# A change to a kernel

A Trainium2 kernel in Tile. Each change is traced through the code before it is run; then its result is given, and at the end why.

## The inputs

From the reference program:

~~~python
D_MODEL = 1024
BATCH = 1
SEQ = 128
DEPTH = 2
DEC_BATCH = 1
DEC_SEQ = 256
PAST_LEN = 128
GRID_W = 64
N_MIXERS = 2
N_REC = (DEPTH + 1) // 2
N_ATT = DEPTH // 2
HEAD_DIM = 128
N_HEADS = D_MODEL // HEAD_DIM
N_KV_HEADS = 2
GROUP = N_HEADS // N_KV_HEADS
QKV_DIM = (N_HEADS + 2 * N_KV_HEADS) * HEAD_DIM
ROPE_THETA = 10000.0
Q_BLOCK = 128
D_RNN = D_MODEL
LRU_BLOCKS = 16
LRU_BLOCK_W = D_RNN // LRU_BLOCKS
CONV_W = 4
LRU_C = 8.0
D_FF = 2816
N_SUB = 3
EPS = 1e-6
kernel_name = "hybrid_rglru_gqa_prefix_diffusion_step"
F32 = jnp.float32
_drawn_inputs = setup_inputs
def setup_inputs(seed: int = 0) -> dict:
    key = jax.random.key(seed)
    ks = jax.random.split(key, 26)
    def nrm(k, shape, s):
        return jax.random.normal(k, shape, F32) * s
    u = jax.random.uniform(ks[15], (N_REC, 2, D_RNN), F32, minval=0.9, maxval=0.999)
    a0 = u ** (1.0 / LRU_C)
    lam = jnp.log(a0) - jnp.log1p(-a0)
    return {
        "x_prompt": nrm(ks[0], (BATCH, SEQ, D_MODEL), 1.0),
        "x_sample": nrm(ks[1], (DEC_BATCH, DEC_SEQ, D_MODEL), 1.0),
        "c": nrm(ks[2], (DEC_BATCH, D_MODEL), 1.0),
        "state_lru": nrm(ks[3], (DEC_BATCH, N_REC, 2, D_RNN), 0.5),
        "cache_k": nrm(ks[4], (DEC_BATCH, N_ATT, PAST_LEN, N_KV_HEADS, HEAD_DIM), 1.0),
        "cache_v": nrm(ks[5], (DEC_BATCH, N_ATT, PAST_LEN, N_KV_HEADS, HEAD_DIM), 1.0),
        "c_ctx": nrm(ks[6], (D_MODEL,), 1.0),
        "mod_w": nrm(ks[7], (DEPTH, D_MODEL, N_SUB * 3 * D_MODEL), 0.5 * D_MODEL ** -0.5),
        "mod_b": nrm(ks[8], (DEPTH, N_SUB * 3 * D_MODEL), 0.02),
        "norm_g": 1.0 + nrm(ks[9], (DEPTH, N_SUB, D_MODEL), 0.02),
        "ffn_w_gu": nrm(ks[10], (DEPTH, 2, D_MODEL, 2 * D_FF), D_MODEL ** -0.5),
        "ffn_w_down": nrm(ks[11], (DEPTH, 2, D_FF, D_MODEL), D_FF ** -0.5),
        "lru_w_in": nrm(ks[12], (N_REC, D_MODEL, 2 * D_RNN), D_MODEL ** -0.5),
        "lru_conv_w": nrm(ks[13], (N_REC, CONV_W, D_RNN), CONV_W ** -0.5),
        "lru_conv_b": nrm(ks[14], (N_REC, D_RNN), 0.01),
        "lru_gate_w": nrm(ks[16], (N_REC, 2, 2, LRU_BLOCKS, LRU_BLOCK_W, LRU_BLOCK_W), LRU_BLOCK_W ** -0.5),
        "lru_gate_b": nrm(ks[17], (N_REC, 2, 2, D_RNN), 0.01),
        "lru_lambda": lam,
        "lru_w_out": nrm(ks[18], (N_REC, D_RNN, D_MODEL), D_RNN ** -0.5),
        "att_w_qkv": nrm(ks[19], (N_ATT, D_MODEL, QKV_DIM), D_MODEL ** -0.5),
        "att_q_g": 1.0 + nrm(ks[20], (N_ATT, HEAD_DIM), 0.02),
        "att_k_g": 1.0 + nrm(ks[21], (N_ATT, HEAD_DIM), 0.02),
        "att_w_o": nrm(ks[22], (N_ATT, N_HEADS * HEAD_DIM, D_MODEL), (N_HEADS * HEAD_DIM) ** -0.5),
        "final_g": 1.0 + nrm(ks[23], (D_MODEL,), 0.02),
    }
def setup_inputs(seed=0):
    import zlib
    import numpy as np
    out = dict(_drawn_inputs(seed))
    spreads = {}
    factors = {'cache_k': 4.985,
     'cache_v': 3.96,
     'lru_gate_b': 8.0,
     'att_q_g': 8.0,
     'att_k_g': 8.032,
     'final_g': 8.371}
    for name, (base, spread) in spreads.items():
        noise = np.random.default_rng([zlib.crc32(name.encode()), seed]).standard_normal(out[name].shape)
        drawn = base * np.exp(spread * noise) if base else spread * noise
        out[name] = __import__('jax').numpy.asarray(drawn.astype(out[name].dtype))
    for name, factor in factors.items():
        out[name] = (out[name] * factor).astype(out[name].dtype)
    return out
~~~

## The kernel

This version passes the check below. Parts that the changes do not touch are left out, as marked.

~~~python
from contextlib import ExitStack, contextmanager
import concourse.bass as bass
import concourse.tile as tile
from concourse import mybir
from concourse.masks import make_identity
from concourse._compat import with_exitstack
F32 = mybir.dt.float32
F32R = mybir.dt.float32r
I32 = mybir.dt.int32
AF = mybir.ActivationFunctionType
ALU = mybir.AluOpType
AX = mybir.AxisListType
PSUM = bass.MemoryType.PSUM
P = 128
D = 1024
KD = D // P
NP = 128
NS = 256
N = NP + NS
DFF = 2816
KF = DFF // P
HD = 128
NH = 8
NKV = 2
EPS = 1e-6
GP = slice(0, NP)
GS = slice(NP, N)
GRP = (GP, GS)
NB = N + 2
ALL = slice(0, N)
AUG = slice(0, NB)
NTM = 72
LH = 6
LKO = 4
HG = "babababa"
DH = False
XD = True
YD = True
GD = True
# ... lines 40 to 45 stand in the diff
for _n, _c in (("mod_b", 144), ("norm_g", 48), ("conv_w", 32), ("conv_b", 8), ("gate_b", 32), ("lam", 16),
               ("state", 16), ("final_g", 8), ("cvec", 16), ("q_g", 1), ("k_g", 1)):
    SM[_n] = (_o, _c)
    _o += _c
SMC = _o
class Net:
    def __init__(self, ctx, tc, a):
        self.tc, self.nc, self.a = tc, tc.nc, a
        nc = self.nc
        E = ctx.enter_context
        self.res = E(tc.tile_pool(name="res", bufs=1))
        self.wp = E(tc.tile_pool(name="wp", bufs=1))
        self.tp = E(tc.tile_pool(name="tp", bufs=1))
        self.sp = E(tc.tile_pool(name="sp", bufs=4))
        self.mm = E(tc.tile_pool(name="mm", bufs=7, space=PSUM))
        self.mi = E(tc.tile_pool(name="mi", bufs=1, space=PSUM))
        r = self.res
        self.X = r.tile([P, KD, N], F32, name="X")
        self.hh = r.tile([P, KD, NB], F32R, name="hh")
        self.hl = r.tile([P, KD, NB], F32R, name="hl")
        self.ident = r.tile([P, P], F32, name="ident")
        self.ones = r.tile([P, P], F32, name="ones")
        self.small = r.tile([P, SMC], F32, name="small")
# ... lines 69 to 73 left out
                    self.mod[l, s, t] = r.tile([P, KD, 2], F32, name=f"m{l}{s}{t}")
        self.fillq = []
        self.last = {}
    def sm(self, name, lo=0, n=None):
        o, c = SM[name]
        return self.small[:, o + lo:o + lo + (c if n is None else n)]
    @contextmanager
    def phase(self):
# ... lines 82 to 92 stand in the diff
    def bank(self):
        return self.mm.tile([P, 512], F32, tag="b", name="b")
    def misc(self):
        return self.mi.tile([P, 512], F32, tag="m", name="m")
    def weights(self, src, cols, dve=False):
        nc = self.nc
        raw = self.wp.tile([P, 1024], F32, tag="raw", name="raw", bufs=3)
        nc.sync.dma_start(raw[:, :cols], src)
        hi = self.wp.tile([P, 1024], F32R, tag="hi", name="hi", bufs=7)
        lo = self.wp.tile([P, 1024], F32R, tag="lo", name="lo", bufs=7)
        if dve:
            nc.vector.tensor_copy(hi[:, :cols], raw[:, :cols])
        else:
            nc.scalar.activation(hi[:, :cols], raw[:, :cols], AF.Copy)
        nc.vector.tensor_tensor(out=lo[:, :cols], in0=raw[:, :cols], in1=hi[:, :cols].bitcast(F32), op=ALU.subtract)
        return hi, lo
    def split(self, hi, lo, src, dve=False):
        if dve:
            self.nc.vector.tensor_copy(hi, src)
        else:
            self.nc.scalar.activation(hi, src, AF.Copy)
        return self.nc.vector.tensor_tensor(out=lo, in0=src, in1=hi.bitcast(F32), op=ALU.subtract)
    def mm3(self, out, lh, ll, rh, rl, start, stop):
        mm = self.nc.tensor.matmul
        first = mm(out, lhsT=lh, rhs=rh, start=start, stop=False)
        mm(out, lhsT=lh, rhs=rl, start=False, stop=False)
        mm(out, lhsT=ll, rhs=rh, start=False, stop=stop)
        return first
    def mmk(self, out, w, wk, k, cols, start, stop, xh=None, xl=None):
        xh = self.hh if xh is None else xh
        xl = self.hl if xl is None else xl
        c = slice(wk * P, wk * P + P)
        return self.mm3(out, w[0][:, c], w[1][:, c], xh[:, k, cols], xl[:, k, cols], start, stop)
    def mod_pe(self, l, n):
        nc = self.nc
        raw = self.wp.tile([P, 1024], F32, tag="raw", name="raw", bufs=3)
        nc.sync.dma_start(raw, self.a["mod_w"][l, n])
        ps = self.misc()
        for k in range(KD):
# ... lines 132 to 150 stand in the diff
        if prev is not None:
            self.tc.add_manual_dep(ins.ins, prev.ins.name,
                                   mybir.DependencyInfo(mybir.DependencyClass.NoSync, mybir.DependencyReason.DATA),
                                   reason="order")
        self.last[key] = ins
        return ins
    def col2(self, ap, n=KD):
        return ap.rearrange("p (k o) -> p k o", o=1).to_broadcast([P, n, 2])
    def mod_end(self, l, s, t, ks=slice(0, KD)):
        nc = self.nc
        m = self.mod[l, s, t][:, ks, :]
        n = ks.stop - ks.start
        b = self.col2(self.sm("mod_b", l * NTM + (s * 3 + t) * KD + ks.start, n), n)
        if t == 1:
            nc.vector.scalar_tensor_tensor(out=m, in0=m, scalar=1.0, in1=b, op0=ALU.add, op1=ALU.add)
            g = self.col2(self.sm("norm_g", (l * 3 + s) * KD + ks.start, n), n)
            nc.vector.tensor_tensor(out=m, in0=m, in1=g, op=ALU.mult)
        else:
            nc.vector.tensor_tensor(out=m, in0=m, in1=b, op=ALU.add)
            if t == 2 and s != 1:
                nc.vector.tensor_scalar(out=m, in0=m, scalar1=0.5, scalar2=None, op0=ALU.mult)
    def fill(self, n):
# ... lines 173 to 183 stand in the diff
        for _ in range(3):
            nc.vector.scalar_tensor_tensor(out=t, in0=y, scalar=-0.5, in1=y, op0=ALU.mult, op1=ALU.mult)
            nc.vector.tensor_tensor(out=t, in0=t, in1=v, op=ALU.mult)
            nc.vector.scalar_tensor_tensor(out=y, in0=t, scalar=1.5, in1=y, op0=ALU.add, op1=ALU.mult)
        return y
    def diag(self, col):
        d = self.sp.tile([P, P], F32, tag="dg", name="dg", bufs=3)
        self.nc.vector.tensor_scalar(out=d, in0=self.ident, scalar1=col, scalar2=None, op0=ALU.mult)
        return d
    def spread(self, out, y, n, key=None):
        for i in range(n):
            d = self.diag(y[:, i:i + 1])
            m = self.nc.tensor.matmul(out[:, i * P:(i + 1) * P], lhsT=self.ones, rhs=d, start=True, stop=True)
            if key:
                self.chain(key, m)
    def square(self, m):
        nc = self.nc
        if m == 0:
            self.acc = self.tp.tile([P, N], F32, tag="acc", name="acc", bufs=2)
        q = self.acc if m == 0 else self.t()
        nc.scalar.activation(q, self.X[:, m, :], AF.Square)
        if m == KD - 1:
            self.sq = q
        elif m:
            nc.vector.tensor_tensor(out=self.acc, in0=self.acc, in1=q, op=ALU.add)
# ... lines 209 to 211 left out
    def stats(self):
        nc = self.nc
        ps = self.misc()
        st = ps[:, N:]
# ... lines 216 to 220 left out
    def norm_end(self):
        self.spread(self.nps, self.ny, 3, "pe")
        self.R = self.tp.tile([P, N], F32, tag="R", name="R", bufs=2)
        self.nc.scalar.activation(self.R, self.nps[:, :N], AF.Copy)
    def pre(self, l, s, k):
        nc = self.nc
        for g in range(2):
            x, G = self.X[:, k, GRP[g]], self.mod[l, s, 1][:, k, g:g + 1]
            hi = self.hh[:, k, GRP[g]]
            nc.scalar.activation(hi, x, AF.Copy, scale=G)
            nc.vector.scalar_tensor_tensor(out=self.hl[:, k, GRP[g]], in0=x, scalar=G, in1=hi.bitcast(F32),
                                           op0=ALU.mult, op1=ALU.subtract)
    def shift_cols(self, l, s, ks=slice(0, KD)):
        self.split(self.hh[:, ks, N:NB], self.hl[:, ks, N:NB], self.mod[l, s, 0][:, ks, :])
    def hgen(self, l, s, k):
        nc = self.nc
        t = self.t()
        G, B = self.mod[l, s, 1], self.mod[l, s, 0]
        if HG[k] == "b":
# ... lines 240 to 242 left out
            for g in range(2):
                b, hi = B[:, k, g:g + 1], self.hh[:, k, GRP[g]]
# ... lines 245 to 252 left out
    def done(self, nxt, m):
        self.square(m)
        if nxt is None:
            if m == KD - 1:
                self.final()
            return
        if m == 0:
            self.shift_cols(*nxt)
        self.pre(*nxt, m)
    def update(self, l, s, m, b):
        for g in range(2):
            x = self.X[:, m, GRP[g]]
            self.nc.vector.scalar_tensor_tensor(out=x, in0=b[:, GRP[g]], scalar=self.mod[l, s, 2][:, m, g:g + 1], in1=x,
                                                op0=ALU.mult, op1=ALU.add)
    def bias(self, b):
        c = self.sp.tile([P, 2], F32, tag="bc", name="bc", bufs=8)
        self.nc.vector.tensor_copy(c, b[:, N:NB])
        return c
    def head(self, l, s, tiles, evac, ko=KD - 2, at=(6, 13)):
        banks = [self.bank() for _ in tiles]
        n = len(tiles)
        order = [(k, i) for k in range(ko) for i in range(n)]
        order += [(k, i) for i in range(n) for k in range(ko, KD)]
        self.last["pe"] = None
        for j, (k, i) in enumerate(order):
            if j == at[0]:
                self.stats()
            if j == at[1]:
                self.norm_end()
            first = self.mmk(banks[i][:, AUG], tiles[i], k, k, AUG, k == 0, k == KD - 1)
            if j <= at[1]:
                self.chain("pe", first)
        for k in range(ko):
            self.hgen(l, s, k)
        for i in range(n):
            evac(i, banks)
        for k in range(ko, KD):
            self.hgen(l, s, k)
    def plain(self, w):
        b = self.bank()
# ... lines 293 to 305 stand in the diff
            x = self.t()
            nc.scalar.activation(x, bg[:, ALL], AF.Silu)
            nc.vector.tensor_tensor(out=x, in0=x, in1=bu[:, ALL], op=ALU.mult)
            finish(j, x)
        def ev(i, banks):
            if i % 2 == 0:
                return
            bg, bu = banks[i - 1], banks[i]
            x, u = self.t(), self.t()
            cg, cu = self.bias(bg), self.bias(bu)
            nc.vector.tensor_tensor(out=x, in0=bg[:, ALL], in1=self.R, op=ALU.mult)
            nc.vector.tensor_tensor(out=u, in0=bu[:, ALL], in1=self.R, op=ALU.mult)
            for g in range(2):
                nc.scalar.activation(x[:, GRP[g]], x[:, GRP[g]], AF.Silu, bias=cg[:, g:g + 1])
# ... lines 320 to 328 stand in the diff
            evac(j, *b2)
            self.fill(fills[0] * (j + 1 - hp) // (KF - hp) - fills[0] * (j - hp) // (KF - hp))
        for m in range(KD):
            ws = [self.weights(dn[l, f, m, :, c:min(c + 1024, DFF)], min(1024, DFF - c)) for c in range(0, DFF, 1024)]
            b = self.bank()
            for k in range(KF):
                c = slice((k % 8) * P, (k % 8) * P + P)
                w = ws[k // 8]
                self.mm3(b[:, ALL], w[0][:, c], w[1][:, c], hid[:, k, :], hid[:, KF + k, :], k == 0, k == KF - 1)
            self.update(l, s, m, b)
            self.done(nxt, m)
            if m < 2:
                self.fill(fills[1] * (m + 1) // 2 - fills[1] * m // 2)
    def out_proj(self, l, src, xh, xl, nxt, B=KD - 2, ko=4):
        tiles = [self.weights(src[m], D) for m in range(B)]
        banks = [self.bank() for _ in range(B)]
        for k in range(ko):
            for w, b in zip(tiles, banks):
                self.mmk(b[:, ALL], w, k, k, ALL, k == 0, False, xh, xl)
        for m, (w, b) in enumerate(zip(tiles, banks)):
            for k in range(ko, KD):
                self.mmk(b[:, ALL], w, k, k, ALL, False, k == KD - 1, xh, xl)
            self.update(l, 1, m, b)
            self.done(nxt, m)
        for m in range(B, KD):
            w = self.weights(src[m], D)
            b = self.bank()
            for k in range(KD):
                self.mmk(b[:, ALL], w, k, k, ALL, k == 0, k == KD - 1, xh, xl)
            self.update(l, 1, m, b)
            self.done(nxt, m)
    def lru_prep(self):
        nc = self.nc
        sp = self.res
        n = 16
        lam = self.sm("lam")
        z = sp.tile([P, n], F32, name="lz")
        q = sp.tile([P, n], F32, name="lq")
        u = sp.tile([P, n], F32, name="lu")
        self.cl = sp.tile([P, n], F32, name="lc")
        self.ncl = sp.tile([P, n], F32, name="lnc")
        V = nc.vector
        V.tensor_scalar(out=z, in0=lam, scalar1=-1.0, scalar2=None, op0=ALU.mult)
        V.tensor_tensor(out=q, in0=z, in1=lam, op=ALU.min)
        V.tensor_scalar(out=u, in0=z, scalar1=0.0, scalar2=None, op0=ALU.max)
        nc.scalar.activation(z, q, AF.Exp)
        V.tensor_scalar(out=q, in0=z, scalar1=2.0, scalar2=None, op0=ALU.add)
        V.reciprocal(out=q, in_=q)
        V.tensor_tensor(out=z, in0=z, in1=q, op=ALU.mult)
        V.tensor_tensor(out=q, in0=z, in1=z, op=ALU.mult)
        c = self.cl
        V.tensor_scalar(out=c, in0=q, scalar1=1.0 / 17, scalar2=1.0 / 15, op0=ALU.mult, op1=ALU.add)
        for i in (13, 11, 9, 7, 5, 3, 1):
            V.tensor_tensor(out=c, in0=c, in1=q, op=ALU.mult)
            V.tensor_scalar(out=c, in0=c, scalar1=1.0 / i, scalar2=None, op0=ALU.add)
        V.tensor_tensor(out=c, in0=c, in1=z, op=ALU.mult)
        V.scalar_tensor_tensor(out=c, in0=c, scalar=2.0, in1=u, op0=ALU.mult, op1=ALU.add)
        V.tensor_scalar(out=c, in0=c, scalar1=8.0, scalar2=None, op0=ALU.mult)
        V.tensor_scalar(out=self.ncl, in0=c, scalar1=-1.0, scalar2=None, op0=ALU.mult)
    def lru(self, nxt):
        nc = self.nc
        V, S = nc.vector, nc.scalar
        a = self.a
        T_ = self.ph.tile
# ... lines 393 to 412 left out
        def conv(k, b, raw=False):
# ... lines 414 to 428 left out
        def gates(k):
# ... lines 430 to 433 left out
            for d in range(2):
                for g in range(2):
                    c = slice(((k % 2) * 4 + d * 2 + g) * P, ((k % 2) * 4 + d * 2 + g + 1) * P)
                    ps = self.bank()
# ... lines 438 to 443 left out
        def decay(k):
            for d in range(2):
                L(tt(k, d), rr(k, d), AF.Tanh, scale=self.cl[:, d * KD + k:d * KD + k + 1])
                L(rr(k, d), rr(k, d), AF.Exp, scale=self.ncl[:, d * KD + k:d * KD + k + 1])
            for d in range(2):
                q = self.t(LP)
                S.activation(q, rr(k, d), AF.Square)
                V.scalar_tensor_tensor(out=tt(k, d), in0=q, scalar=1.0, in1=tt(k, d), op0=ALU.add, op1=ALU.mult)
        def drive(k):
            L(pair(ttt, k, 3), pair(ttt, k, 3), AF.Sqrt)
            V.tensor_tensor(out=pair(ixt, k, 4), in0=pair(ixt, k, 4), in1=pair(ttt, k, 3), op=ALU.mult)
        def scan(k):
            h = []
            for d in range(2):
                o = tt(k, d)[:, :N]
                for g in range(2):
                    src = slice(0, NP) if g == 0 else slice(130, LP)
                    A_, U_, O_ = rr(k, d)[:, src], ix(k, d)[:, src], o[:, GRP[g]]
                    if d:
                        A_, U_, O_ = A_[:, ::-1], U_[:, ::-1], O_[:, ::-1]
                    V.tensor_tensor_scan(out=O_, data0=A_, data1=U_,
                                         initial=self.sm("state", d * KD + k, 1) if g else 0.0,
                                         op0=ALU.mult, op1=ALU.add)
                h.append(o)
                col = NP - 1 if d == 0 else 0
                V.tensor_copy(self.nst[:, d * KD + k:d * KD + k + 1], o[:, col:col + 1])
            V.tensor_tensor(out=xct[:, k, :N], in0=h[0], in1=h[1], op=ALU.add)
        def outy(k):
            y = xct[:, k, :N]
            V.tensor_tensor(out=y, in0=y, in1=gy(k), op=ALU.mult)
# ... lines 474 to 479 stand in the diff
        def xb(k):
            conv(k, self.plain(self.weights(w_in[k], D, DH)))
        def yb(k):
            b = self.plain(self.weights(w_in[KD + k], D, DH))
            if GD:
                V.tensor_copy(gy(k), b[:, :N])
            else:
                S.activation(gy(k), b[:, :N], AF.Copy)
# ... lines 488 to 491 left out
        ops = {"M": mods, "x": xb, "y": yb, "g": gates, "G": gelu, "E": decay, "Q": drive, "S": scan, "O": outy}
        for tok in PROG.split():
            for k in tok[1:]:
                ops[tok[0]](int(k))
        nc.sync.dma_start(a["new_state"], self.nst)
        self.out_proj(0, a["lru_w_out"], yh, yl, nxt)
    def attn(self, nxt):
# ... lines 499 to 508 stand in the diff
        oh, ol = take(KD * N), take(KD * N)
        oh = oh.rearrange("p (k n) -> p k n", n=N)
        ol = ol.rearrange("p (k n) -> p k n", n=N)
# ... lines 512 to 517 stand in the diff
        nc.sync.dma_start(cs, a["rope"])
        nc.sync.dma_start(perm, a["perm"])
        nc.sync.dma_start(ck, a["cache"])
# ... lines 521 to 636 stand in the diff
        for k in range(KD):
            y = self.t()
# ... lines 639 to 685 stand in the diff
def kernel(**inputs):
    import numpy as np
    import concourse.bacc as bacc
    from concourse.bass_utils import run_bass_kernel_spmd
    def arr(n):
        return np.asarray(inputs[n])
    def cols(x):
        return x.reshape(-1, P).T
    def wtiles(w):
        k, n = w.shape[-2:]
        w = w.reshape(w.shape[:-2] + (k // P, P, n // P, P))
        nd = w.ndim
        w = w.transpose(tuple(range(nd - 4)) + (nd - 2, nd - 3, nd - 4, nd - 1))
        return np.ascontiguousarray(w.reshape(w.shape[:-2] + (k,)))
    h = {}
    x = np.concatenate([arr("x_prompt")[0], arr("x_sample")[0]], axis=0)
    h["x"] = np.ascontiguousarray(x.T.reshape(KD, P, N).transpose(1, 0, 2))
    cv = np.stack([arr("c_ctx"), arr("c")[0]], axis=0)
    h["cv"] = np.ascontiguousarray(cv)
    parts = {
# ... lines 706 to 708 left out
        "cvec": cv.reshape(2, KD, P).transpose(2, 1, 0).reshape(P, 2 * KD),
        "q_g": cols(arr("att_q_g")), "k_g": cols(arr("att_k_g")),
    }
    h["small"] = np.ascontiguousarray(np.concatenate([parts[n] for n in SM], axis=1))
    mw = arr("mod_w")
    mod = np.ascontiguousarray(mw.transpose(0, 2, 1).reshape(2, NTM, P, D))
    mod[0, :KD] = wtiles(mw[0, :, :D])
    mod[0, 7 * KD:8 * KD] = wtiles(mw[0, :, 7 * D:8 * D])
    h["mod_w"] = mod
    h["gu"] = wtiles(arr("ffn_w_gu"))
# ... lines 719 to 727 left out
    wq = arr("att_w_qkv")[0]
    h["w_qkv"] = wtiles(wq[:, :10 * P])
    h["w_v"] = np.ascontiguousarray(wq[:, 10 * P:].reshape(2, 4, P, 2 * P).transpose(0, 2, 1, 3).reshape(2, P, D))
    h["w_o"] = wtiles(arr("att_w_o")[0])
# ... lines 732 to 736 left out
    inv = (np.float32(10000.0) ** (-np.arange(nf, dtype=np.float32) / np.float32(nf))).astype(np.float32)
    rope = np.zeros((P, 2, NS), np.float32)
# ... lines 739 to 746 left out
    perm = np.zeros((P, P), np.float32)
# ... lines 748 to 755 left out
    for n, shape in (("y", (KD, P, N)), ("new_state", (P, 16)), ("new_k", (NKV, P, NP)), ("new_v", (NP, 2 * P))):
# ... lines 757 to 763 left out
    st = np.ascontiguousarray(r["out_new_state"].T).reshape(1, 1, 2, D)
# ... lines 765 to 767 left out
~~~

## The check

Each version is built for the chip and then run in the instruction-level simulator with its race detector on. The run must end, and the outputs must be finite and agree with the reference within bounds. A version can fail by a data race, a semaphore race, a deadlock, NaN or inf, wrong values, a read of memory that it has not written, or a refusal by the build. The simulator fills memory that was never written with NaN and refuses most reads of bytes that still belong to an earlier tile. Tile gives a tile its slot at its first write; tiles of one tag take their slots in the order in which the code first writes them, while other ready work may be reordered; a deadlock over slots is found when the kernel is built.

## Change 1, to the kernel above

~~~diff
--- before.py
+++ after.py
@@ -40,6 +40,10 @@
 PROG = "g0 x6 g1 x7 g2 g3 E012 y0 Q012 y1 S012 M01 g4 y2 g5 M2 y3 E345 M3 y4 Q345 M4 y5 S345 M5 g6 y6 M6 g7 M7 G012345 y7 E67 Q67 S67 O012345 G67 O67"
 RSQRT_MAGIC = 1597463007.0
 SLOT = 392
+AH = 6
+PIN = True
+ADG = True
+APROG = "v006 Tab v106 U01 v206 T23 v068 v168 v268 p4 ja ka c0 jb c1 kb s0 c2 p5 s1 T45 t0 c3 s2 t1 m0 p6 c4 s3 t2 m1 c5 s4 t3 m2 p7 c6 s5 t4 m3 T67 c7 s6 t5 m4 w006 s7 t6 m5 w106 t7 m6 m7 w206 w068 w168 w268 w308 w408 w508 w608 w708"
 LP = 386
 SM = {}
 _o = 0
@@ -82,11 +86,15 @@
         with self.tc.tile_pool(name="ph", bufs=1) as p:
             self.ph = p
             yield
-    def fill_setup(self):
-        nc = self.nc
-        self.sb = self.ph.tile([P, 2, D], F32, name="sb")
-        nc.sync.dma_start(self.sb, self.a["cv"].rearrange("(o v) d -> o v d", o=1).to_broadcast([P, 2, D]))
-        nc.scalar.activation(self.sb, self.sb, AF.Silu)
+    @contextmanager
+    def filling(self):
+        nc = self.nc
+        with self.tc.tile_pool(name="fp", bufs=1) as p:
+            self.fp = p
+            self.sb = p.tile([P, 2, D], F32, name="sb")
+            nc.sync.dma_start(self.sb, self.a["cv"].rearrange("(o v) d -> o v d", o=1).to_broadcast([P, 2, D]))
+            nc.scalar.activation(self.sb, self.sb, AF.Silu)
+            yield
     def t(self, w=N, dt=F32):
         t = self.tp.tile([P, SLOT], dt, tag="t", name="t", bufs=9)
         return t[:, :w]
@@ -132,19 +140,22 @@
             nc.tensor.matmul(ps[:, :2], lhsT=raw[:, k * P:(k + 1) * P], rhs=self.sT[:, k, :], start=k == 0, stop=k == KD - 1)
         st, k = divmod(n, KD)
         nc.vector.tensor_copy(self.mod[l, st // 3, st % 3][:, k, :], ps[:, :2])
-    def mod_col(self, l, n, end=True):
-        nc = self.nc
-        raw = self.ph.tile([P, 1024], F32, tag="mraw", name="mraw", bufs=2)
-        nc.sync.dma_start(raw, self.a["mod_w"][l, n])
+    def mod_dot(self, l, n, raw):
+        nc = self.nc
         st, k = divmod(n, KD)
         m = self.mod[l, st // 3, st % 3]
         for v in range(2):
-            junk = self.ph.tile([P, 1024], F32, tag="junk", name="junk", bufs=1)
+            junk = self.fp.tile([P, 1024], F32, tag="junk", name="junk", bufs=1)
             i = nc.vector.tensor_tensor_reduce(
                 out=junk, in0=raw, in1=self.sb[:, v, :], scale=1.0, scalar=0.0,
                 op0=ALU.mult, op1=ALU.add, accum_out=m[:, k, v:v + 1])
             self.chain("fill", i)
-        if end and k == KD - 1:
+    def mod_col(self, l, n):
+        raw = self.fp.tile([P, 1024], F32, tag="mraw", name="mraw", bufs=2)
+        self.nc.sync.dma_start(raw, self.a["mod_w"][l, n])
+        self.mod_dot(l, n, raw)
+        st, k = divmod(n, KD)
+        if k == KD - 1:
             self.mod_end(l, st // 3, st % 3)
     def chain(self, key, ins):
         prev = self.last.get(key)
@@ -173,11 +184,9 @@
         for _ in range(n):
             if self.fillq:
                 self.mod_col(*self.fillq.pop(0))
-    def rstd(self, ps, n, inv):
-        nc = self.nc
-        v = self.sp.tile([P, 8], F32, tag="rv", name="rv")[:, :n]
-        y = self.sp.tile([P, 8], F32, tag="ry", name="ry")[:, :n]
-        t = self.sp.tile([P, 8], F32, tag="rt", name="rt")[:, :n]
+    def rstd(self, ps, n, inv, pool=None):
+        nc = self.nc
+        v, y, t = [(pool or self.sp).tile([P, 24 if pool else 4], F32, tag=x, name=x, bufs=3)[:, :n] for x in ("rv", "ry", "rt")]
         nc.vector.tensor_scalar(out=v, in0=ps, scalar1=inv, scalar2=EPS, op0=ALU.mult, op1=ALU.add)
         nc.vector.tensor_scalar(out=y.bitcast(I32), in0=v.bitcast(I32), scalar1=-0.5, scalar2=RSQRT_MAGIC,
                                 op0=ALU.mult, op1=ALU.add)
@@ -293,13 +302,11 @@
         for k in range(KD):
             self.mmk(b[:, ALL], w, k, k, ALL, k == 0, k == KD - 1)
         return b
-    def ffn(self, l, s, fills, nxt, hp=3):
+    def ffn(self, l, s, fills, nxt, tiles=None, hp=3):
         nc = self.nc
         f = s // 2
         gu, dn = self.a["gu"], self.a["down"]
         hid = self.ph.tile([P, 2 * KF, N], F32R, name="hid")
-        if fills[0]:
-            self.fill_setup()
         def finish(j, x):
             self.last["fill"] = self.split(hid[:, j, :], hid[:, KF + j, :], x)
         def evac(j, bg, bu):
@@ -320,9 +327,8 @@
                 nc.vector.scalar_tensor_tensor(out=x[:, GRP[g]], in0=u[:, GRP[g]], scalar=cu[:, g:g + 1], in1=x[:, GRP[g]],
                                                op0=ALU.add, op1=ALU.mult)
             finish(i // 2, x)
-        tiles = []
-        for j in range(hp):
-            tiles += [self.weights(gu[l, f, j], D), self.weights(gu[l, f, KF + j], D)]
+        if tiles is None:
+            tiles = [self.gu_tile(l, f, i) for i in range(2 * hp)]
         self.head(l, s, tiles, ev)
         for j in range(hp, KF):
             b2 = [self.plain(self.weights(gu[l, f, i], D)) for i in (j, KF + j)]
@@ -474,6 +480,7 @@
             self.split(yh[:, k, :], yl[:, k, :], y, YD)
         def gelu(k):
             L(gy(k), gy(k), AF.Gelu_apprx_tanh)
+        self.lru_prep()
         w_in = a["lru_w_in"]
         tiles = [self.weights(w_in[m], D) for m in range(LH)]
         self.head(0, 1, tiles, lambda i, banks: conv(i, banks[i], True), ko=LKO)
@@ -499,10 +506,17 @@
         nc = self.nc
         V, S, T = nc.vector, nc.scalar, nc.tensor
         a = self.a
+        G = NH // NKV
         cnt = [0]
         def take(w, dt=F32R):
             cnt[0] += 1
             return self.ph.tile([P, w], dt, name=f"at{cnt[0]}")
+        def mm(*args, **kw):
+            return self.chain("pe", T.matmul(*args, **kw)) if PIN else T.matmul(*args, **kw)
+        def mm3(out, lh, ll, rh, rl, start, stop):
+            mm(out, lhsT=lh, rhs=rh, start=start, stop=False)
+            mm(out, lhsT=lh, rhs=rl, start=False, stop=False)
+            mm(out, lhsT=ll, rhs=rh, start=False, stop=stop)
         KP = [(take(P), take(P)) for _ in range(NKV)]
         KA = [(take(N), take(N)) for _ in range(NKV)]
         VV = [(take(2 * P), take(2 * P)) for _ in range(4)]
@@ -512,6 +526,7 @@
         Q = [(take(N), take(N)) for _ in range(3)]
         PTP = [(take(P), take(P)) for _ in range(2)]
         PTS = [(take(3 * NS), take(3 * NS)) for _ in range(2)]
+        xs = [take(N, F32) for _ in range(8)]
         cs = take(2 * NS, F32).rearrange("p (a b) -> p a b", b=NS)
         perm = take(P, F32)
         ck = take(4 * P, F32).rearrange("p (a b) -> p a b", b=P)
@@ -521,116 +536,166 @@
         for kv in range(NKV):
             self.split(KA[kv][0][:, :P], KA[kv][1][:, :P], ck[:, kv, :])
         self.split(VV[0][0], VV[0][1], ck[:, 2:4, :].rearrange("p a b -> p (a b)"))
-        def rope(x, sw):
-            T.matmul(sw, lhsT=perm, rhs=x, start=True, stop=True)
+        ids = {"a": 0, "b": 1, **{str(h): 2 + h for h in range(NH)}}
+        sq, rs, qs, nqs, kr, ss, ww, st = {}, {}, {}, {}, {}, {}, {}, []
+        gg = lambda i: self.sm("k_g" if i < 2 else "q_g")
+        xt = lambda i: xs[i % 8]
+        def raw(i, b):
+            x = xt(i)
+            sq[i] = self.bias(b)
+            V.tensor_tensor(out=x, in0=b[:, ALL], in1=self.R, op=ALU.mult)
+        def raw2(i):
+            x, q, c = xt(i), self.t(), sq[i]
+            cg = self.ph.tile([P, 2], F32, tag="cg", name="cg", bufs=4)
+            V.tensor_scalar(out=cg, in0=c, scalar1=gg(i), scalar2=None, op0=ALU.mult)
+            for g in range(2):
+                S.activation(q[:, GRP[g]], x[:, GRP[g]], AF.Square, bias=c[:, g:g + 1])
+            for g in range(2):
+                S.activation(x[:, GRP[g]], x[:, GRP[g]], AF.Identity, scale=gg(i), bias=cg[:, g:g + 1])
+            sq[i] = q
+        def qkv(i):
+            w = self.weights(a["w_qkv"][(i + 8) % 10], D)
+            b = self.bank()
+            for k in range(KD):
+                c = slice(k * P, k * P + P)
+                mm3(b[:, ALL], w[0][:, c], w[1][:, c], self.hh[:, k, ALL], self.hl[:, k, ALL], k == 0, k == KD - 1)
+            q = self.t()
+            S.activation(q, b[:, ALL], AF.Square)
+            S.activation(xt(i), b[:, ALL], AF.Copy, scale=gg(i))
+            sq[i] = q
+        def stat(tiles):
+            if not st:
+                st.append(self.misc())
+            for i in tiles:
+                q, j = sq.pop(i), len(st) - 1
+                for c in range(3):
+                    mm(st[0][:, 3 * j + c:3 * j + c + 1], lhsT=q[:, c * P:(c + 1) * P], rhs=self.ones[:, 0:1], start=True, stop=True)
+                st.append(i)
+        def rst():
+            m, tiles = st[0], st[1:]
+            st.clear()
+            n = 3 * len(tiles)
+            y = self.rstd(m[:, :n], n, 1.0 / HD, self.ph)
+            sc = self.ph.tile([P, 24], F32, tag="sc", name="sc", bufs=3)
+            ns = self.ph.tile([P, 24], F32, tag="ns", name="ns", bufs=3)
+            V.tensor_scalar(out=sc[:, :n], in0=y, scalar1=HD ** -0.5, scalar2=None, op0=ALU.mult)
+            V.tensor_scalar(out=ns[:, :n], in0=y, scalar1=-HD ** -0.5, scalar2=None, op0=ALU.mult)
+            for j, i in enumerate(tiles):
+                rs[i], qs[i], nqs[i] = [z[:, 3 * j:3 * j + 3] for z in (y, sc, ns)]
+        def rope(x):
+            sw = self.misc()[:, :NS]
+            mm(sw, lhsT=perm, rhs=x, start=True, stop=True)
             t2 = self.t(NS)
             V.tensor_tensor(out=t2, in0=sw, in1=cs[:, 1, :], op=ALU.mult)
             V.tensor_tensor(out=x, in0=x, in1=cs[:, 0, :], op=ALU.mult)
             V.tensor_tensor(out=x, in0=x, in1=t2, op=ALU.add)
-        def load(b, gname, raw):
-            x, sq = self.t(), self.t()
-            if raw:
-                c = self.bias(b)
-                V.tensor_tensor(out=x, in0=b[:, ALL], in1=self.R, op=ALU.mult)
-                for g in range(2):
-                    S.activation(sq[:, GRP[g]], x[:, GRP[g]], AF.Square, bias=c[:, g:g + 1])
-                    V.tensor_scalar(out=x[:, GRP[g]], in0=x[:, GRP[g]], scalar1=c[:, g:g + 1], scalar2=self.sm(gname),
-                                    op0=ALU.add, op1=ALU.mult)
-            else:
-                S.activation(sq, b[:, ALL], AF.Square)
-                V.tensor_scalar(out=x, in0=b[:, ALL], scalar1=self.sm(gname), scalar2=None, op0=ALU.mult)
-            m = self.misc()
-            st = m[:, NS:]
-            for i in range(3):
-                T.matmul(st[:, i:i + 1], lhsT=sq[:, i * P:(i + 1) * P], rhs=self.ones[:, 0:1], start=True, stop=True)
-            return x, self.rstd(st[:, :3], 3, 1.0 / HD), m[:, :NS]
-        def kprep(kv, b, raw):
-            x, y, sw = load(b, "k_g", raw)
-            R = self.bank()
-            self.spread(R, y, 3)
+        def kspread(kv):
+            kr[kv] = self.bank()
+            self.spread(kr[kv], rs[kv], 3, "pe" if PIN else None)
+        def kprep(kv):
+            x, R = xt(kv), kr[kv]
             V.tensor_tensor(out=x, in0=x, in1=R[:, :N], op=ALU.mult)
             nc.sync.dma_start(a["new_k"][kv], x[:, GP])
             self.split(KP[kv][0], KP[kv][1], x[:, GP])
-            rope(x[:, GS], sw)
+            rope(x[:, GS])
             self.split(KA[kv][0][:, P:], KA[kv][1][:, P:], x[:, GS])
-        def vprep(i, ps):
-            v = self.t(2 * P)
-            S.activation(v, ps, AF.Copy)
-            if i == 0:
-                nc.sync.dma_start(a["new_v"], v)
-            self.split(VV[i + 1][0], VV[i + 1][1], v)
-        def soft(ps, pt, w, qs, outh, outl):
-            mx = self.sp.tile([P, 1], F32, tag="mx", name="mx", bufs=6)
-            sm_ = self.sp.tile([P, 1], F32, tag="sm", name="sm", bufs=6)
-            V.tensor_reduce(out=mx, in_=ps, axis=AX.X, op=ALU.max)
-            V.tensor_scalar(out=mx, in0=mx, scalar1=qs, scalar2=-1.0, op0=ALU.mult, op1=ALU.mult)
-            e = self.t(w)
-            S.activation(e, ps, AF.Exp, scale=qs, bias=mx, accum_out=sm_)
-            V.reciprocal(out=sm_, in_=sm_)
-            d = self.diag(sm_)
-            for i in range(w // P):
-                T.matmul(pt[:, i * P:(i + 1) * P], lhsT=e[:, i * P:(i + 1) * P], rhs=d, start=True, stop=True)
-            self.split(outh, outl, pt.rearrange("p (i q) -> p i q", q=P))
-        def qprep(h, b, raw):
-            x, y, sw = load(b, "q_g", raw)
-            qs = self.sp.tile([P, 4], F32, tag="qs", name="qs")
-            V.tensor_scalar(out=qs[:, :3], in0=y, scalar1=HD ** -0.5, scalar2=None, op0=ALU.mult)
-            rope(x[:, GS], sw)
+        def qprep(h):
+            x = xt(2 + h)
+            rope(x[:, GS])
+            self.split(*Q[h % 3], x)
+        def score(h):
+            kv = h // G
             qh, ql = Q[h % 3]
-            self.split(qh, ql, x)
-            return qs
-        def score(h, qs):
-            kv = h // (NH // NKV)
-            qh, ql = Q[h % 3]
-            b = [self.bank() for _ in range(3)]
-            self.mm3(b[0][:, N:], qh[:, GP], ql[:, GP], KP[kv][0], KP[kv][1], True, True)
+            b = [self.bank() for _ in range(2)]
+            mm3(b[0][:, N:], qh[:, GP], ql[:, GP], KP[kv][0], KP[kv][1], True, True)
             for u in range(2):
                 c = slice((u + 1) * P, (u + 2) * P)
-                self.mm3(b[u + 1][:, :N], qh[:, c], ql[:, c], KA[kv][0], KA[kv][1], True, True)
+                mm3(b[u][:, :N], qh[:, c], ql[:, c], KA[kv][0], KA[kv][1], True, True)
+            src = [b[0][:, N:], b[0][:, :N], b[1][:, :N]]
+            mx = self.ph.tile([P, 3], F32, tag="mx", name="mx", bufs=4)
+            sm_ = self.ph.tile([P, 3], F32, tag="sm", name="sm", bufs=4)
+            for u in range(3):
+                V.tensor_reduce(out=mx[:, u:u + 1], in_=src[u], axis=AX.X, op=ALU.max)
+            V.tensor_tensor(out=mx, in0=mx, in1=nqs[2 + h], op=ALU.mult)
+            e = [self.t(P if u == 0 else N) for u in range(3)]
+            for u in range(3):
+                S.activation(e[u], src[u], AF.Exp, scale=qs[2 + h][:, u:u + 1], bias=mx[:, u:u + 1], accum_out=sm_[:, u:u + 1])
+            V.reciprocal(out=sm_, in_=sm_)
+            dg = []
+            for u in range(3):
+                d = self.ph.tile([P, P], F32, tag="ds", name="ds", bufs=6)
+                if ADG:
+                    S.activation(d, self.ident, AF.Copy, scale=sm_[:, u:u + 1])
+                else:
+                    V.tensor_scalar(out=d, in0=self.ident, scalar1=sm_[:, u:u + 1], scalar2=None, op0=ALU.mult)
+                dg.append(d)
+            ss[h] = (b, src, e, dg)
+        def trans(h):
+            b, src, e, dg = ss[h]
             pp = PTP[h % 2]
-            soft(b[0][:, N:], b[0][:, N:], P, qs[:, 0:1], *[x.rearrange("p (i q) -> p i q", q=P) for x in pp])
             ps = [x.rearrange("p (i q) -> p i q", q=NS) for x in PTS[h % 2]]
-            for u in range(2):
-                soft(b[u + 1][:, :N], b[u + 1][:, :N], N, qs[:, u + 1:u + 2], *[x[:, :, u * P:(u + 1) * P] for x in ps])
-            return b[0], pp, ps
-        def mixv(h, o, pp, ps):
-            kv = h // (NH // NKV)
+            out = [pp] + [[x[:, :, u * P:(u + 1) * P] for x in ps] for u in range(2)]
+            for u in range(3):
+                n = src[u].shape[-1] // P
+                for i in range(n):
+                    mm(src[u][:, i * P:(i + 1) * P], lhsT=e[u][:, i * P:(i + 1) * P], rhs=dg[u], start=True, stop=True)
+            for u in range(3):
+                self.split(*out[u], src[u] if u == 0 else src[u].rearrange("p (i q) -> p i q", q=P))
+            ss[h] = (b[1], pp, ps)
+        def mixv(h):
+            o, pp, ps = ss.pop(h)
+            kv = h // G
             d = slice(kv * P, (kv + 1) * P)
-            self.mm3(o[:, GP], VV[1][0][:, d], VV[1][1][:, d], pp[0], pp[1], True, True)
+            mm3(o[:, GP], VV[1][0][:, d], VV[1][1][:, d], pp[0], pp[1], True, True)
             for i, vi in enumerate((0, 2, 3)):
-                self.mm3(o[:, GS], VV[vi][0][:, d], VV[vi][1][:, d], ps[0][:, i, :], ps[1][:, i, :], i == 0, i == 2)
+                mm3(o[:, GS], VV[vi][0][:, d], VV[vi][1][:, d], ps[0][:, i, :], ps[1][:, i, :], i == 0, i == 2)
             self.split(oh[:, h, :], ol[:, h, :], o[:, :N])
-        wq = a["w_qkv"]
-        order = [8, 9, 0, 1]
-        tiles = [self.weights(wq[m], D) for m in order]
-        qs, st = {}, {}
-        def vtok(i):
-            ps = self.bank()[:, :2 * P]
+        def vpart(i, ks):
             c = slice(i * P, (i + 1) * P)
-            for k in range(KD):
+            for k in ks:
                 w = vw[k // 4]
                 kc = slice((k % 4) * 2 * P, (k % 4 + 1) * 2 * P)
-                self.mm3(ps, self.hh[:, k, c], self.hl[:, k, c], w[0][:, kc], w[1][:, kc], k == 0, k == KD - 1)
-            vprep(i, ps)
-        def ev(i, banks):
-            if i < 2:
-                kprep(i, banks[i], True)
+                mm3(vb[i][:, :2 * P], self.hh[:, k, c], self.hl[:, k, c], w[0][:, kc], w[1][:, kc], k == 0, k == KD - 1)
+            if ks[-1] == KD - 1:
+                ps = vb[i][:, :2 * P]
+                if i == 0:
+                    v = self.t(2 * P)
+                    S.activation(v, ps, AF.Copy)
+                    nc.sync.dma_start(a["new_v"], v)
+                    ps = v
+                self.split(VV[i + 1][0], VV[i + 1][1], ps)
+        def wout(m, ks):
+            if m not in ww:
+                ww[m] = (self.weights(a["w_o"][m], D), self.bank())
+            w, b = ww[m]
+            for k in ks:
+                c = slice(k * P, k * P + P)
+                mm3(b[:, ALL], w[0][:, c], w[1][:, c], oh[:, k, :], ol[:, k, :], k == 0, k == KD - 1)
+            if ks[-1] == KD - 1:
+                self.update(1, 1, m, b)
+                self.done(nxt, m)
+        tiles = [self.weights(a["w_qkv"][(i + 8) % 10], D) for i in range(AH)]
+        self.head(1, 1, tiles, lambda i, banks: raw(i, banks[i]))
+        vw = [self.weights(a["w_v"][i], D) for i in range(2)]
+        vb = [self.bank() for _ in range(3)]
+        S.activation(take(1, F32), self.R[:, 0:1], AF.Exp)
+        for i in range(AH):
+            raw2(i)
+        for tok in APROG.split():
+            c, r = tok[0], tok[1:]
+            if c == "v":
+                i, lo, hi = map(int, r)
+                vpart(i, range(lo, hi))
+            elif c in "TU":
+                stat([ids[x] for x in r])
+                if c == "T":
+                    rst()
+            elif c == "w":
+                m, lo, hi = map(int, r)
+                wout(m, range(lo, hi))
             else:
-                qs[i - 2] = qprep(i - 2, banks[i], True)
-        self.head(1, 1, tiles, ev)
-        vw = [self.weights(a["w_v"][i], D) for i in range(2)]
-        for i in range(3):
-            vtok(i)
-        for h in range(2, NH + 3):
-            if h >= 3:
-                mixv(h - 3, *st.pop(h - 3))
-            if h < NH:
-                b = self.plain(self.weights(wq[h], D))
-            if h - 2 < NH:
-                st[h - 2] = score(h - 2, qs.pop(h - 2))
-            if h < NH:
-                qs[h] = qprep(h, b, False)
-        self.out_proj(1, a["w_o"], oh, ol, nxt)
+                {"j": lambda: kspread(ids[r]), "k": lambda: kprep(ids[r]), "p": lambda: qkv(ids[r]), "c": lambda: qprep(int(r)), "s": lambda: score(int(r)),
+                 "t": lambda: trans(int(r)), "m": lambda: mixv(int(r))}[c]()
     def final(self):
         nc = self.nc
         self.norm()
@@ -639,47 +704,55 @@
             nc.vector.scalar_tensor_tensor(out=y, in0=self.X[:, k, :], scalar=self.sm("final_g", k, 1), in1=self.R,
                                            op0=ALU.mult, op1=ALU.mult)
             nc.sync.dma_start(self.a["y"][k], y)
-    def start(self):
+    def start(self, tiles):
         nc, a = self.nc, self.a
         T_ = self.ph.tile
         sh = T_([P, KD, D], F32, name="sh")
-        nc.sync.dma_start(self.small, a["small"])
+        sc = T_([P, KD, D], F32, name="sc")
         make_identity(nc, self.ident)
         nc.gpsimd.memset(self.ones, 1.0)
         nc.scalar.activation(self.sT.rearrange("p k v -> p (k v)"), self.sm("cvec"), AF.Silu)
-        self.fill_setup()
         ps = self.bank()[:, :2 * KD].rearrange("p (n v) -> p n v", v=2)
         for k in range(KD):
-            self.mod_col(0, KD + k, False)
+            nc.sync.dma_start(sc[:, k, :], a["mod_w"][0, KD + k])
+            nc.sync.dma_start(self.X[:, k, :], a["x"][:, k, :])
             nc.sync.dma_start(sh[:, k, :], a["mod_w"][0, k])
-            nc.sync.dma_start(self.X[:, k, :], a["x"][:, k, :])
+            self.mod_dot(0, KD + k, sc[:, k, :])
             for kk in range(KD):
                 nc.tensor.matmul(ps[:, k, :], lhsT=sh[:, k, kk * P:(kk + 1) * P], rhs=self.sT[:, kk, :],
                                  start=kk == 0, stop=kk == KD - 1)
             nc.vector.tensor_copy(self.mod[0, 0, 0][:, k, :], ps[:, k, :])
-            for t in range(2):
+            for t in (1, 0):
                 self.mod_end(0, 0, t, slice(k, k + 1))
+            self.pre(0, 0, k)
             self.shift_cols(0, 0, slice(k, k + 1))
             self.square(k)
-            self.pre(0, 0, k)
+            for _ in range(2):
+                if len(tiles) < 6:
+                    tiles.append(self.gu_tile(0, 0, len(tiles)))
+    def gu_tile(self, l, f, i):
+        return self.weights(self.a["gu"][l, f, i // 2 + KF * (i % 2)], D)
     def run(self):
         self.nst = self.res.tile([P, 16], F32, name="nst")
         self.fillq = [(0, n) for n in range(16, 72) if n // KD != 7] + [(1, n) for n in range(72)]
-        with self.phase():
-            self.start()
-        self.lru_prep()
-        with self.phase():
-            self.ffn(0, 0, (38, 2), (0, 1), 3)
+        self.nc.sync.dma_start(self.small, self.a["small"])
+        with self.filling():
+            tiles = []
+            with self.phase():
+                self.start(tiles)
+            with self.phase():
+                self.ffn(0, 0, (38, 2), (0, 1), tiles)
         with self.phase():
             self.lru((0, 2))
-        with self.phase():
-            self.ffn(0, 2, (32, 0), (1, 0))
-        with self.phase():
-            self.ffn(1, 0, (40, 0), (1, 1))
+        with self.filling():
+            with self.phase():
+                self.ffn(0, 2, (40, 0), (1, 0))
+            with self.phase():
+                self.ffn(1, 0, (40, 0), (1, 1))
         with self.phase():
             self.attn((1, 2))
         with self.phase():
-            self.ffn(1, 2, (8, 0), None)
+            self.ffn(1, 2, (0, 0), None)
 @with_exitstack
 def tile_step(ctx: ExitStack, tc: tile.TileContext, a):
     Net(ctx, tc, a).run()
~~~

### Trace

1. Hunks in the diff's order.
- Constants: `AH`, `PIN`, `ADG` and the token string `APROG`.
- `fill_setup` becomes `filling`, with pool `fp` holding `sb`, `mraw` and `junk`.
- `mod_col` splits into `mod_dot` plus a DMA.
- `rstd` takes a pool; tags `rv`, `ry`, `rt`, bufs 3, width 24 or 4.
- `ffn` takes `tiles`, using `gu_tile`.
- `lru_prep` moves into `lru`.
- `attn` is rewritten: `xs` (8 tiles), tags `cg`, `sc`, `ns`, `mx`, `sm`, `ds`, PSUM tags `b` (7) and `m` (1), tag `t` (9).
- `start` gains `sc`, loses `mod_col`, and builds six gu tiles.
- `run` changes phases and fill counts.

2. Fill counts: does every modulation column arrive in time? The queue holds 48 entries of layer 0 and 72 of layer 1. The three filling ffns pop 40, 40 and 40, which makes 120. The first 40 are n=16..55; the next eight, n=64..71, come early in `ffn(0, 2)`, before its `update`. The 32 after them cover layer 1, n=0..31, before `done` uses n=0..15. The last 40 finish layer 1 ahead of `attn`. Columns 56..63 stay with `mods`, whose lines are left out. The counts agree.

3. `start`: are operands written before use? `small` is loaded by `self.nc.sync.dma_start(self.small, ...)` before the phase. Column k of `sc` is loaded, then `mod_dot` writes `mod[0,0,1]`, `mod_end` for t=1 runs, and `pre` follows. `mod[0,0,0]` gets its copy and `mod_end` before `shift_cols`. Two tiles at k=0, 1 and 2 give six weights against `bufs=7`; indices 0..5 map to j=0, KF, 1, KF+1, 2, KF+2, the order `ev` pairs. `sb` and `junk` live in `fp`, open in both phases. Closed.

4. Space in `attn`, per partition. `res`: 12288 + 2·12352 + 1024 + 1288 plus small tiles gives about 40.9 kB. `wp` is 17·4096 = 69632; `tp` about 20256; `sp` about 2.1 kB. `ph`: KP 2048, KA 6144, VV 8192, oh/ol 24576, Q 9216, PTP 2048, PTS 12288, xs 12288, cs/perm/ck 4608, ds 3072, small tags about 1.9 kB: about 86.3 kB. Total is near 219.2 kB. The ffn phase of the passing version has `hid` 67584 plus sb/mraw/junk 20480 = 88064 on the same base, which is more. So the allocation that already fits is larger, and this one adds no new peak.

5. Head evacuation and banks. Six head banks, then three `vb`. `raw` reads `b` through `self.bias(b)` and a multiply, so the banks free in order; one spare plus freed ones serve `vb`. Six `bc` tiles sit within eight. `raw2` then holds six `t` tiles (`sq`), within nine; `Tab`, `U01` and `T23` release them before `v068` asks for its `t`. `U01` keeps the single `m` bank until `T23`; only `v206` lies between, and it takes no `misc`. No cycle there.

6. Middle of `APROG`: slots. Around `p4 ... s0 c2 p5 s1 T45` the live `t` tiles are q of head 4, three e of head 0, q of head 5 and three e of head 1: eight, with `rope`'s `t2` as transient. At `s5`, q6, q7, e4 and e5 again make eight. Banks: `s2` holds at most six of seven. Each release is by an instruction earlier in the text, so the chained PE order does not close a loop.

7. Does q lose its norm? `score` uses `qs[2+h]` and `nqs[2+h]`; `c6` precedes `T67`, but `qprep` only reads `xt(8)` and `s6` comes after `T67`. `xs[0]` is reused by `p6` after `ka`, and `xs[1]` by `p7` after `kb`. Indices `(i + 8) % 10` give 8, 9, 0..7. Sound.

8. PSUM writes. `trans` writes diagonal products over the scores in `src[u]`, after Exp has read them, each matmul with `start=True, stop=True`. The Trainium skill's PSUM page says `first_mm` clears a bank's bits, not its data, so complete single groups do not harm each other. In `mixv` the GP group ends before the GS group starts in `b[1]`. Closed by program order in `mixv`.

9. Output projection tokens: are all of `oh`'s columns written before each `w`? `oh[:, h, :]` and `ol[:, h, :]` are written only by `self.split(oh[:, h, :], ol[:, h, :], o[:, :N])` in `mixv(h)`. The tail runs `... t4 m3 T67 c7 s6 t5 m4 w006 s7 t6 m5 w106 t7 m6 m7 w206 w068 ...`. Token `w006` splits into m=0, lo=0, hi=6, so `wout(0, range(0, 6))` runs k=0,1,2,3,4,5. Before it stand m0, m1, m2, m3 and m4. `m5` comes two tokens after `s7`, so k=5 reads `oh[:, 5, :]` and `ol[:, 5, :]` with no writer yet.

10. Could something else order or fill those bytes? `oh` and `ol` are fresh `take(KD * N)` tiles, with no memset and no other writer in `attn`. In this kernel a dependency points only to earlier accesses, so the later `m5` split is a write after read, not a supply. `chain("pe")` further pins w006's matmuls ahead of those of `m5`, so no reordering repairs it. The bytes are either never written or remain from tiles of earlier `ph` phases such as `hid`; either way the read is invalid. The next tokens are fine: `w106` follows `m5`, and `w206` and `w068` follow `m7`.

11. Remaining operands: `S.activation(d, self.ident, AF.Copy, scale=...)` takes a per-partition scale, which the Trainium skill's ScalarE page allows as a pointer operand. `rstd` views of width 24 hold at most 12 values. Nothing further.

12. Weighing: the one fault found is certain on every schedule, at k=5 of `w006`. Everything earlier in the run closed. The simulator should stop at the matmul reading `oh[:, 5, :]` as a read of unwritten or earlier-tile bytes, ahead of any NaN or wrong value in an output. The forecast is G.

Verdict before the run: it reads memory that it has not written, or goes out of bounds (chance of passing: 4 in 100).

### Result

The version read memory that it had not written, or went out of bounds.

~~~text
RuntimeError: Attempt to read data for sbuf tensor at17_9663 (id: 1371) accessed memory that's potentially conflicting with
  - hid_7056 (line 309, id: 976)
~~~

## Trying a fix

Step 9 found this fault. `at17` is `oh`: `KP` and `KA` take four names each, `VV` eight, `oh` the next. The conflicting bytes belong to `hid`, the ffn tile. A repair must read column 5 after `m5`, hence `w005` now and `w058` later.

~~~diff
--- before.py
+++ after.py
@@ -44,5 +44,5 @@
 PIN = True
 ADG = True
-APROG = "v006 Tab v106 U01 v206 T23 v068 v168 v268 p4 ja ka c0 jb c1 kb s0 c2 p5 s1 T45 t0 c3 s2 t1 m0 p6 c4 s3 t2 m1 c5 s4 t3 m2 p7 c6 s5 t4 m3 T67 c7 s6 t5 m4 w006 s7 t6 m5 w106 t7 m6 m7 w206 w068 w168 w268 w308 w408 w508 w608 w708"
+APROG = "v006 Tab v106 U01 v206 T23 v068 v168 v268 p4 ja ka c0 jb c1 kb s0 c2 p5 s1 T45 t0 c3 s2 t1 m0 p6 c4 s3 t2 m1 c5 s4 t3 m2 p7 c6 s5 t4 m3 T67 c7 s6 t5 m4 w005 s7 t6 m5 w106 t7 m6 m7 w206 w058 w168 w268 w308 w408 w508 w608 w708"
 LP = 386
 SM = {}
~~~

`w005` reads columns 0 to 4, all written by `m0` to `m4`; `w058` adds 5 to 7 after `m7`, so each column enters the sum once, with start at k=0 and stop at k=7. Bank and weight counts stay as they were, since the tile of m=0 is held over the same span. `w106` and `w206` already follow `m5`. The remaining risk is a later fault or wrong value that the stopped run never reached. Chance of passing: 90 in 100.

The patched version passed the check.

The passing run confirms that `w005` and `w058` remove the fault, and that the rest of the run, which the first failure had cut off, meets the check; the patched version was not run on a chip. The patch cures the fault. It gives up only the early k=5 products of m=0, which had no valid data to use. Moving `w006` behind `m5` is another place to mend, which no run tested.

## Why change 1 failed

The rule that decides the case is that a read such as this matmul's needs an earlier write of the same bytes through the same tile in program order; bytes that still belong to an earlier tile do not count. It comes from the check's stated rules; the missing writer is in the code. A dependency tracks earlier accesses, so nothing makes the k=5 matmul of `w006` wait for the split of `m5`.

Before the change, `self.out_proj(1, a["w_o"], oh, ol, nxt)` stood after the loop that ran every `mixv`, so all eight columns were written first.

A chip would be harmed (not run): the same program multiplies leftover `hid` data into `update(1, 1, 0, b)`.

The trace in hindsight. Step 9 decided it, by expanding the range of `w006` and looking for a writer of each column. Step 10 closed the escape routes and named `hid` as the possible owner, which the message confirms. Step 2 left columns 56 to 63 to `mods`, whose lines are left out. The patched version changes only the two tokens of m=0 and passed, so the check does not object to the slots, banks and space of steps 4 to 8.

To carry over. When a hand-written order of work reads part of a tile before all of it is written, as the tokens here do with a reduction over k, expand each read's range and check that every part of it has its writer earlier in program order.
